# A change to a kernel

A Trainium2 kernel in Tile for eight cores. Each change is traced through the code before it is run; then its result is given, and at the end why.

## The inputs

From the reference program:

~~~python
D_MODEL = 2048
BATCH = 1
SEQ = 256
DEPTH = 2
HEAD_DIM = 128
HA = 8
GA = 2
RA = HA // GA
HB = 8
WIN = 128
BLK = 128
GRID_W = 64
NA_KH = 8
NA_KW = 16
ROT_DIM = HEAD_DIM // 4
ROPE_THETA = 500000.0
D_FF = 5632
CONV_W = 3
EPS = 1e-6
NEG_INF = -1e30
QA_W = HA * HEAD_DIM
KA_W = GA * HEAD_DIM
QB_W = HB * HEAD_DIM
IN_SIZES = (QA_W, KA_W, KA_W, QB_W, QB_W, QB_W, D_MODEL, D_MODEL)
IN_COLS = QA_W + 2 * KA_W + 3 * QB_W + 2 * D_MODEL
kernel_name = "hybrid_window_gqa_neighbourhood_convffn_adaln"
_drawn_inputs = setup_float32
def setup_float32(seed: int = 0) -> dict:
    key = jax.random.key(0)
    ks = jax.random.split(key, 22)
    def nrm(k, shape, scale):
        return jax.random.normal(k, shape, jnp.float32) * scale
    L, D = DEPTH, D_MODEL
    return {
        "x": nrm(ks[0], (BATCH, SEQ, D), 1.0),
        "c": nrm(ks[1], (BATCH, D), 1.0),
        "ada_w": nrm(ks[2], (L, D, 6 * D), 0.5 * D ** -0.5),
        "ada_b": nrm(ks[3], (L, 6 * D), 0.02),
        "norm_mix": 1.0 + nrm(ks[4], (L, D), 0.05),
        "norm_ffn": 1.0 + nrm(ks[5], (L, D), 0.05),
        "w_in": nrm(ks[6], (L, D, IN_COLS), D ** -0.5),
        "qn_a": 1.0 + nrm(ks[7], (L, HEAD_DIM), 0.05),
        "kn_a": 1.0 + nrm(ks[8], (L, HEAD_DIM), 0.05),
        "qn_b": 1.0 + nrm(ks[9], (L, HEAD_DIM), 0.05),
        "kn_b": 1.0 + nrm(ks[10], (L, HEAD_DIM), 0.05),
        "sink_a": nrm(ks[11], (L, HA), 1.0),
        "rel_bias_b": nrm(ks[12], (L, HB, 2 * NA_KH - 1, 2 * NA_KW - 1), 0.5),
        "w_proj_a": nrm(ks[13], (L, QA_W, D), QA_W ** -0.5),
        "w_proj_b": nrm(ks[14], (L, QB_W, D), QB_W ** -0.5),
        "w_out": nrm(ks[15], (L, D, D), D ** -0.5),
        "w_up": nrm(ks[16], (L, D, 2 * D_FF), D ** -0.5),
        "conv_w": nrm(ks[17], (L, CONV_W, 2 * D_FF), CONV_W ** -0.5),
        "conv_b": nrm(ks[18], (L, 2 * D_FF), 0.02),
        "w_down": nrm(ks[19], (L, D_FF, D), D_FF ** -0.5),
    }
def setup_float32(seed=0):
    import zlib
    import numpy as np
    out = dict(_drawn_inputs(seed))
    spreads = {}
    factors = {'norm_mix': 8.0,
     'qn_a': 8.0,
     'kn_a': 8.0,
     'qn_b': 8.0,
     'kn_b': 8.0,
     'sink_a': 8.0,
     'conv_b': 7.016}
    for name, (base, spread) in spreads.items():
        noise = np.random.default_rng([zlib.crc32(name.encode()), seed]).standard_normal(out[name].shape)
        drawn = base * np.exp(spread * noise) if base else spread * noise
        out[name] = __import__('jax').numpy.asarray(drawn.astype(out[name].dtype))
    for name, factor in factors.items():
        out[name] = (out[name] * factor).astype(out[name].dtype)
    return out
def setup_inputs():
    return {k: jnp.asarray(v).astype(jnp.bfloat16) for k, v in setup_float32(0).items()}
~~~

## The kernel

This version passes the check below.

~~~python
from collections import deque
import ml_dtypes
import numpy as np
import concourse.bass as bass
import concourse.tile as tile
from concourse import mybir
A = mybir.AluOpType
AF = mybir.ActivationFunctionType
F32 = mybir.dt.float32
F32R = mybir.dt.float32r
F16 = mybir.dt.float16
U16 = mybir.dt.uint16
BF = mybir.dt.bfloat16
X = mybir.AxisListType.X
ENG = mybir.EngineType
ALL = [list(range(8))]
EPS = 1e-6
NEG = -1e30
FF = 5632
FC = 704
HALF = ((0, 128), (128, 128))
CONV = ((0, 127), (127, 129))
def input_shard_spec():
    c8 = ("core_a", "core_b", "hbm")
    return {
        "norm_mix": (None, c8),
        "norm_ffn": (None, c8),
        "w_proj_a": (None, None, c8),
        "w_proj_b": (None, None, c8),
        "w_out": (None, None, c8),
        "w_down": (None, c8, None),
    }
def _tables():
    p = np.arange(128)
    ident = np.eye(128)
    rot = np.zeros((128, 32))
    for i in range(16):
        rot[i + 16, i] = -1.0
        rot[i, i + 16] = 1.0
    pos = np.arange(256)
    inv = np.float32(500000.0) ** (-np.arange(0, 32, 2, dtype=np.float32) / np.float32(32))
    ang = (pos[None, :].astype(np.float32) * inv[:, None].astype(np.float32)).astype(np.float64)
    trig = np.zeros((2, 32, 2, 256))
    trig[:, :, 0] = 1.0
    for h in range(2):
        trig[0, 16 * h:16 * h + 16, 0] = np.cos(ang)
        trig[0, 16 * h:16 * h + 16, 1] = np.sin(ang)
    k = np.arange(256)
    mask = np.zeros((2, 128, 2, 256))
    for t in range(2):
        q = 255 - (p + 128 * t)
        mask[0, :, t] = np.where(np.abs(q[:, None] - k[None, :]) <= 128, 0.0, NEG)
        start = np.clip(q % 64 - 8, 0, 48)[:, None]
        kc = (k % 64)[None, :]
        mask[1, :, t] = np.where((kc >= start) & (kc < start + 16), 0.0, NEG)
    flag = np.zeros((2, 128, 2))
    flag[0, :, 0] = 1.0
    flag[1, :, 1] = 1.0
    f32 = np.concatenate([ident, rot], axis=1).astype(np.float32)
    b16 = np.concatenate([ident, ident[::-1]], axis=1).astype(ml_dtypes.bfloat16)
    return f32, b16, trig.reshape(2, 32, 512).astype(np.float32), mask.reshape(2, 128, 512).astype(ml_dtypes.bfloat16), \
        flag.astype(np.float32)
def kernel(tc, ins, outs):
    nc = tc.nc
    out = outs[0]
    nc.scalar.preload_act_table_set("natural_log_exp_and_others")
    pid = nc.sync.partition_id()
    apid = nc.scalar.partition_id()
    ppid = nc.tensor.partition_id()
    f_np, b_np, trig_np, mask_np, flag_np = _tables()
    mm = nc.tensor.matmul
    act = nc.scalar.activation
    V = nc.vector
    with tc.sbuf_pool(name="const", bufs=1) as cp, tc.sbuf_pool(name="wts", bufs=1) as wp, \
            tc.sbuf_pool(name="work", bufs=1) as sp, tc.psum_pool(name="ps", bufs=1) as pp, \
            tc.tile_pool(name="dr", bufs=1, space=bass.MemoryType.DRAM) as dp, \
            tc.manual_schedule():
        def bank(tag="a", bufs=5):
            return pp.tile([128, 512], F32, name="pt_" + tag, tag=tag, bufs=bufs)
        def small():
            return bank("s", 2)
        def work(shape, dt, tag, bufs=2):
            return sp.tile(list(shape), dt, name=tag, tag=tag, bufs=bufs)
        def const(shape, dt, name):
            return cp.tile(list(shape), dt, name=name)
        dmas = []
        def load(dst, src, depth=3):
            d = nc.sync.dma_start(out=dst, in_=src)
            if len(dmas) >= depth:
                tc.add_manual_dep(d.ins, dmas[-depth].ins.name,
                                  mybir.DependencyInfo(mybir.DependencyClass.Sync, mybir.DependencyReason.DATA),
                                  reason="queue depth")
            dmas.append(d)
        fillers = deque()
        def fill(n):
            while n > 0 and fillers:
                try:
                    next(fillers[0])
                    n -= 1
                except StopIteration:
                    fillers.popleft()
        def drain(g):
            while g in fillers:
                fill(1)
        def filler(g):
            fillers.append(g)
            return g
        r128 = const([8, 128], BF, "r128")
        rc16 = const([16, 128], BF, "rc16")
        cb = const([128, 256], BF, "cb")
        cf = const([128, 160], F32, "cf")
        r256 = const([16, 256], BF, "r256")
        r704 = work([8, 2, FC], BF, "aT", 1)
        trig = const([32, 2, 256], F32, "trig")
        flag = const([128, 2], F32, "flag")
        maskt = work([128, 512], BF, "PT", 2)
        snk = const([1, 4], BF, "snk")
        tabpad = work([15, 4, 128], BF, "P", 2)
        tabd = dp.tile([15, 4, 128], BF, name="tabd")
        xb = work([128, 2, 256], BF, "P", 2)
        def ada_tile():
            return wp.tile([128, 8, 256], BF, name="ada", tag="ada", bufs=4)
        D = nc.scalar.dma_start
        D(out=rc16[:], in_=ins["c"][0].rearrange("(k p) -> k p", p=128))
        D(out=cb[:], in_=nc.inline_tensor(b_np, name="tab_b")[:, :])
        xs_in = []
        for t in range(2):
            xw = ada_tile()
            xv = xw[:].rearrange("p k c -> p (k c)")
            for h in range(2):
                load(xv[:, 1024 * h:1024 * h + 1024], ins["x"][0, 128 * t:128 * t + 128, 1024 * h:1024 * h + 1024])
            xs_in.append(xv)
        mods = {}
        adaw = {}
        def ada_load(l, parts):
            for part in parts:
                for h in range(2):
                    w = ada_tile()
                    for q in range(2):
                        k0 = 8 * h + 4 * q
                        load(w[:, 4 * q:4 * q + 4, :],
                             ins["ada_w"][l][128 * k0:128 * k0 + 512, bass.ds(pid * 256 + part * 2048, 256)].rearrange(
                                 "(k p) c -> p k c", p=128))
                    adaw[l, part, h] = w
        ada_load(0, (1, 0))
        for l in range(2):
            D(out=r256[6 * l:6 * l + 6, :],
              in_=ins["ada_b"][l].rearrange("(s c) -> s c", s=6)[:, bass.ds(apid * 256, 256)])
        D(out=r256[12:14, :], in_=ins["norm_mix"][:, :])
        D(out=r256[14:16, :], in_=ins["norm_ffn"][:, :])
        D(out=cf[:], in_=nc.inline_tensor(f_np, name="tab_f")[:, :])
        V.memset(tabpad[:], 0.0)
        ones = const([128, 128], F32, "ones")
        onesr = const([128, 128], F32R, "onesr")
        onesb = const([1, 128], BF, "onesb")
        epsc = const([128, 1], F32, "epsc")
        ident16 = const([128, 128], F16, "ident16")
        V.memset(ones[:], 1.0)
        V.tensor_copy(onesr[:], ones[:])
        V.memset(onesb[:], 1.0)
        V.memset(epsc[:], EPS)
        ident, rot = cf[:, 0:128], cf[0:32, 128:160]
        identb, revb = cb[:, 0:128], cb[:, 128:256]
        V.tensor_copy(ident16[:], identb)
        cs = const([128, 16], F32, "cs")
        cr = const([128, 16], F32, "cr")
        csb = const([128, 16, 2], BF, "csb")
        ps = small()
        mm(ps[:, 0:16], rc16[:], identb[0:16, 0:16], start=True, stop=True)
        V.tensor_copy(cr[:], ps[:, 0:16])
        act(cs[:], cr[:], AF.Exp, scale=-1.0)
        act(cs[:], cs[:], AF.Ln, bias=1.0)
        act(cs[:], cs[:], AF.Exp, scale=-1.0)
        V.tensor_tensor(cs[:], cs[:], cr[:], A.mult)
        V.tensor_copy(csb[:, :, 0], cs[:])
        V.tensor_tensor(csb[:, :, 1], cs[:], csb[:, :, 0], A.subtract)
        sq0 = const([128, 2], F32, "sq0")
        junk = work([128, 2, 2048], BF, "H", 2)
        act(junk[:, 0, :], xs_in[0], AF.Square, accum_out=sq0[:, 0:1])
        V.scalar_tensor_tensor(junk[:, 1, :], xs_in[1], 1.0, xs_in[1], A.mult, A.mult, accum_out=sq0[:, 1:2])
        def rows_of(tot, blocks, want_inv=True):
            nb = len(blocks)
            L = work([128, 2], F32, "nl")
            act(L[:, 0:nb], tot, AF.Ln, bias=epsc[:], scale=1.0 / 2048)
            res = []
            for s in (-0.5, 0.5):
                c = work([128, 2], F32, "nc_%d" % (s > 0))
                act(c[:, 0:nb], L[:, 0:nb], AF.Exp, scale=s)
                res.append(c)
            return res
        def bcast(ps, off, col, blocks):
            o = off
            for b, m in enumerate(blocks):
                if m == 1:
                    mm(ps[:, o:o + 1], ones[0:1, :], col[0:1, b:b + 1], start=True, stop=True)
                else:
                    dg = work([128, 128], F32, "diag")
                    V.tensor_scalar(dg[0:m, 0:m], ident[0:m, 0:m], col[0:m, b:b + 1], None, A.mult)
                    mm(ps[:, o:o + m], ones[0:m, :], dg[0:m, 0:m], start=True, stop=True)
                o += m
        pre = work([128, 256], F32, "pre")
        ipre = work([128, 256], F32, "ipre")
        rc, ic = rows_of(sq0[:], (128, 128))
        xT = work([128, 2, 256], F32, "xT")
        g1all = const([128, 8, 4], F32, "g1all")
        def modcol(l):
            if l not in mods:
                mods[l] = work([128, 6, 2], F32, "mod")
            return mods[l]
        def ada_gen(l, part, extra=None):
            mod = modcol(l)
            s = bank("ada", 1)
            n = 0
            for k in range(16):
                w = adaw[l, part, k // 8]
                for j in range(2):
                    mm(s[:, 2 * j:2 * j + 2], w[:, k % 8, 128 * j:128 * j + 128], csb[:, k, :],
                       start=k == 0 and j == 0, stop=k == 15 and j == 1)
                    n += 1
                    if n % 5 == 0:
                        yield
            sv = s[:, 0:4].rearrange("p (j h) -> p j h", h=2)
            V.tensor_tensor(mod[:, part, :], sv[:, :, 0], p256[:, :, 6 * l + part], A.add)
            V.tensor_tensor(mod[:, part, :], sv[:, :, 1], mod[:, part, :], A.add)
            yield
        def gfac(l, part, base):
            g = work([128, 2], F32, "gfac")
            V.tensor_scalar(g[:], modcol(l)[:, part, :], 1.0, None, A.add)
            V.tensor_tensor(g[:], g[:], p256[:, :, base + l], A.mult)
            return g
        def gather(dst, src, sem_pattern="R p f -> S p R f", how="repeat"):
            with tc.collective(replica_groups=ALL, shared_outs=[dst[:]], sems=1) as cc:
                inc = cc.remote_dma_broadcast_einops(dst[:], src[:], remote_sem=cc.sems[0], **{how: sem_pattern})
                cc.wait_inc(cc.sems[0], inc, acquire=[dst[:]])
        psr = small()
        bcast(psr, 0, rc, (128, 128))
        rs0 = work([128, 256], F32, "post", 2)
        V.tensor_copy(rs0[:], psr[:, 0:256])
        V.tensor_scalar(pre[:], rs0[:], 1.0, None, A.min)
        bcast(psr, 256, ic, (128, 128))
        V.tensor_scalar(ipre[:], psr[:, 256:512], 1.0, None, A.max)
        p256 = const([128, 2, 16], F32, "p256")
        ps = small()
        for j in range(2):
            mm(ps[:, 16 * j:16 * j + 16], r256[:, 128 * j:128 * j + 128], identb[0:16, 0:16], start=True, stop=True)
        V.tensor_copy(p256[:].rearrange("p a b -> p (a b)"), ps[:, 0:32])
        for _ in ada_gen(0, 1):
            pass
        xn = []
        for g in range(8):
            if g == 4:
                for _ in ada_gen(0, 0):
                    pass
                g0 = gfac(0, 1, 12)
                gsh = const([128, 4], F32, "gsh")
                V.tensor_copy(gsh[:, 0:2], g0[:])
                V.tensor_copy(gsh[:, 2:4], modcol(0)[:, 0, :])
                gather(g1all, gsh)
            ps = bank()
            for j in range(2):
                for t in range(2):
                    k = 2 * g + j
                    mm(ps[:, 256 * j + 128 * t:256 * j + 128 * t + 128], xs_in[t][:, 128 * k:128 * k + 128], identb,
                       start=True, stop=True)
            if g % 2 == 0:
                xn.append(work([128, 4, 256], F32, "ag", 5))
            V.tensor_tensor(xn[-1][:, 2 * (g % 2):2 * (g % 2) + 2, :], ps[:].rearrange("p (j t) -> p j t", j=2),
                            rs0[:].unsqueeze(1).broadcast_to([128, 2, 256]), A.mult)
        brev = work([128, 4, 2, 256], BF, "ag", 5)
        S = nc.sync.dma_start
        def small_loads():
            for i, n in enumerate(("qn_a", "kn_a", "qn_b", "kn_b")):
                S(out=r128[2 * i:2 * i + 2, :], in_=ins[n][:, :])
            S(out=flag[:], in_=nc.inline_tensor(flag_np, name="tab_flag")[bass.ds(pid // 4, 1)].rearrange("o p f -> (o p) f"))
            S(out=xb[:], in_=ins["x"][0, :, bass.ds(pid * 256, 256)].rearrange("(t p) c -> p t c", p=128))
            for l in range(2):
                S(out=tabpad[:, 2 * l:2 * l + 2, 48:79],
                  in_=ins["rel_bias_b"][l, bass.ds((pid % 4) * 2, 2)].rearrange("h r c -> r h c"))
            S(out=snk[:].rearrange("o (l h) -> o l h", l=2),
              in_=ins["sink_a"][:, bass.ds((pid % 4) * 2, 2)].unsqueeze(0))
            S(out=trig[:].rearrange("p a t -> p (a t)"),
              in_=nc.inline_tensor(trig_np, name="tab_trig")[bass.ds(pid // 4, 1)].rearrange("o p f -> (o p) f"))
            S(out=maskt[:], in_=nc.inline_tensor(mask_np, name="tab_mask")[bass.ds(pid // 4, 1)].rearrange("o p f -> (o p) f"))
            for l in range(2):
                S(out=r704[3 * l:3 * l + 3],
                  in_=ins["conv_w"][l].rearrange("t (h c) -> t h c", h=2)[:, :, bass.ds(pid * FC, FC)])
            S(out=r704[6:8], in_=ins["conv_b"][:, :].rearrange("l (h c) -> l h c", h=2)[:, :, bass.ds(pid * FC, FC)])
            S(out=tabd[:], in_=tabpad[:])
            for i in range(4):
                for rt in range(4):
                    src = bass.AP(tabd.tensor, tabd[:].offset + (4 + rt) * 512 + 128 * i, [[1, 64], [512, 4], [1, 64]])
                    S(out=brev[64 * (rt % 2):64 * (rt % 2) + 64, i, rt // 2, :].rearrange("p (i c) -> p i c", i=4), in_=src)
        koff = [((ppid + 6) // 8) * ((ppid * -1 + 11) // 8), (ppid + 6) // 8]
        def ring(shape):
            return wp.tile(list(shape), BF, name="ring", tag="ring", bufs=12)
        def load_kc(dst, src, nk):
            for h in range(0, nk, 4):
                load(dst[:, h:h + 4, :], src[128 * h:128 * h + 512].rearrange("(k p) c -> p k c", p=128))
        def load_layer(l):
            w = {}
            f, r4 = pid // 4, pid % 4
            W = ins["w_in"][l]
            offs = (pid * 256 + f * 512, f * 1536 + f * r4 * 256 + 1024, f * 2304 + f * r4 * 256 + 1280,
                    pid * 256 + 4608, pid * 256 + 6656)
            for n, o in zip(("q", "k", "v", "ga", "gb"), offs):
                w[n] = ring([128, 16, 256])
                load_kc(w[n], W[:, bass.ds(o, 256)], 16)
            if l == 0:
                small_loads()
            ada_load(l, (2, 3))
            w["pr"] = ring([128, 16, 256])
            for b, n in enumerate(("w_proj_a", "w_proj_b")):
                load_kc(w["pr"][:, 8 * b:8 * b + 8, :], ins[n][l], 8)
            w["o"] = ring([128, 16, 256])
            load_kc(w["o"], ins["w_out"][l], 16)
            ada_load(l, (4,))
            up = []
            for g in range(2):
                for h in range(2):
                    t = ring([128, 16, 256])
                    load_kc(t, ins["w_up"][l][:, bass.ds(pid * FC + h * FF + 256 * g, 256)], 16)
                    up.append(t)
            for kh in range(2):
                t = ring([128, 8, 384])
                for h in range(2):
                    load_kc(t[:, :, 192 * h:192 * h + 192],
                            ins["w_up"][l][1024 * kh:1024 * kh + 1024, bass.ds(pid * FC + h * FF + 512, 192)], 8)
                up.append(t)
            w["up"] = up
            ada_load(l, (5,))
            dn = []
            for i in range(3):
                t = ring([128, 2, 2048])
                for a in range(2):
                    n = 64 if i + a == 3 else 128
                    for c in range(2):
                        load(t[0:n, a, 1024 * c:1024 * c + 1024],
                             ins["w_down"][l][256 * i + 128 * a:256 * i + 128 * a + n, 1024 * c:1024 * c + 1024])
                dn += [t[:, 0, :], t[:, 1, :]]
            w["dn"] = dn
            if l == 0:
                ada_load(1, (1, 0))
            return w
        def send_norm(x, t0, n, g, sh):
            nb = 1 if n <= 128 else 2
            msg = work([128, 2 * n + 2 * nb + 2], U16, "msg", 2)
            sq = work([128, 2, n], F32R, "w1", 4)
            act(sq[:], x[:, :, t0:t0 + n], AF.Square)
            if n % 128:
                V.memset(msg[:, 2 * n:2 * n + 2 * nb].bitcast(F32), 0.0)
            for j in range(2):
                V.scalar_tensor_tensor(msg[:, j * n:j * n + n].bitcast(F16), x[:, j, t0:t0 + n], g[:, j:j + 1], pre[:, t0:t0 + n],
                                       A.mult, A.mult)
            V.tensor_copy(msg[:, 2 * n + 2 * nb:2 * n + 2 * nb + 2].bitcast(F16), sh)
            s = small()
            for b in range(nb):
                m = min(128, n - 128 * b)
                for j in range(2):
                    mm(s[0:m, b:b + 1], sq[:, j, 128 * b:128 * b + m].bitcast(F32), ones[:, 0:1], start=j == 0, stop=j == 1)
            for b in range(nb):
                m = min(128, n - 128 * b)
                V.tensor_copy(msg[0:m, 2 * n + 2 * b:2 * n + 2 * b + 2].bitcast(F32), s[0:m, b:b + 1])
            R = work([128, 8, 2 * n + 2 * nb + 2], U16, "ag", 5)
            gather(R, msg)
            return R
        def recv_norm(R, H, t0, n, npre, nipre):
            nb = 1 if n <= 128 else 2
            blocks = [min(128, n - 128 * b) for b in range(nb)]
            tot = work([128, 2], F32, "tot")
            V.tensor_reduce(tot[:, 0:nb], R[:, :, 2 * n:2 * n + 2 * nb].bitcast(F32).rearrange("p r b -> p b r"), X, A.add)
            shf = work([128, 8, 2], F32, "shf")
            V.tensor_copy(shf[:], R[:, :, 2 * n + 2 * nb:2 * n + 2 * nb + 2].bitcast(F16))
            rc, ic = rows_of(tot[:, 0:nb], blocks)
            psr = small()
            bcast(psr, 0, rc, blocks)
            post = work([128, 256], F32, "post", 2)
            V.tensor_tensor(post[:, 0:n], psr[:, 0:n], ipre[:, t0:t0 + n], A.mult)
            for r in range(8):
                V.tensor_tensor(H[:, 2 * r:2 * r + 2, t0:t0 + n], R[:, r, 0:2 * n].bitcast(F16).rearrange("p (j t) -> p j t", j=2),
                                post[:, 0:n].unsqueeze(1).broadcast_to([128, 2, n]), A.mult)
                for j in range(2):
                    dst = H[:, 2 * r + j, t0:t0 + n]
                    if j:
                        act(dst, dst, AF.Identity, bias=shf[:, r, j:j + 1])
                    else:
                        V.tensor_scalar(dst, dst, shf[:, r, j:j + 1], None, A.add)
            if npre is not None:
                V.tensor_scalar(npre[:, t0:t0 + n], psr[:, 0:n], 1.0, None, A.min)
                ps2 = small()
                bcast(ps2, 0, ic, blocks)
                V.tensor_scalar(nipre[:, t0:t0 + n], ps2[:, 0:n], 1.0, None, A.max)
        def sigmoid(dst, src):
            e = work(src.shape, F32, "w2", 4)
            act(e[:], src, AF.Exp, scale=-1.0)
            act(e[:], e[:], AF.Ln, bias=1.0)
            act(dst, e[:], AF.Exp, scale=-1.0)
        pend = None
        for l in range(2):
            w = load_layer(l)
            H = work([128, 16, 256], F16, "H", 2)
            Qb, Kb = bank(), bank()
            if l == 0:
                HL = work([128, 16, 256], F16, "H", 2)
                for k in range(16):
                    h32 = work([128, 256], F32, "w1", 4)
                    act(h32[:], xn[k // 4][:, k % 4, :], AF.Identity, bias=g1all[:, k // 2, 2 + k % 2:3 + k % 2],
                        scale=g1all[:, k // 2, k % 2:k % 2 + 1])
                    V.tensor_copy(H[:, k, :], h32[:])
                    V.tensor_tensor(HL[:, k, :], h32[:], H[:, k, :], A.subtract)
                    for i in range(2):
                        for bk, wt in ((Qb, w["q"]), (Kb, w["k"])):
                            for s_, src in enumerate((H, HL)):
                                mm(bk[:, 256 * i:256 * i + 256], wt[:, k, 128 * i:128 * i + 128], src[:, k, :],
                                   start=k == 0 and i == 0 and s_ == 0, stop=k == 15 and i == 1 and s_ == 1)
            else:
                npre, nipre = work([128, 256], F32, "pre"), work([128, 256], F32, "ipre")
                for p, (t0, n) in enumerate(CONV):
                    recv_norm(pend[p], H, t0, n, npre, nipre)
                    for k in range(16):
                        for i in range(2):
                            for bk, wt in ((Qb, w["q"]), (Kb, w["k"])):
                                mm(bk[:, 256 * i + t0:256 * i + t0 + n], wt[:, k, 128 * i:128 * i + 128], H[:, k, t0:t0 + n],
                                   start=k == 0 and i == 0 and p == 0, stop=k == 15 and i == 1 and p == 1)
                pre, ipre = npre, nipre
            if l == 0:
                ps = small()
                mm(ps[:, 0:8], r128[:], identb[0:8, 0:8], start=True, stop=True)
                mm(ps[:, 8:12], onesb[0:1, :], snk[:], start=True, stop=True)
                pc = const([128, 12], F32, "pc")
                V.tensor_copy(pc[:], ps[:, 0:12])
                qkg = const([128, 4], F32, "qkg")
                V.tensor_scalar(qkg[:], pc[:, 0:4], flag[:, 0:1], None, A.mult)
                V.scalar_tensor_tensor(qkg[:], pc[:, 4:8], flag[:, 1:2], qkg[:], A.mult, A.add)
                V.tensor_scalar(qkg[:, 0:2], qkg[:, 0:2], float(128 ** -0.5), None, A.mult)
                snkc = const([128, 4], F32, "snkc")
                nflag = const([128, 1], F32, "nflag")
                V.tensor_scalar(nflag[:], flag[:, 1:2], NEG, None, A.mult)
                V.tensor_scalar(snkc[:], pc[:, 8:12], flag[:, 0:1], nflag[:], A.mult, A.add)
                cw = const([128, 11, 8], F32, "cw")
                ps = small()
                for i in range(4):
                    for h in range(2):
                        n = 8 * (2 * i + h)
                        mm(ps[:, n:n + 8], r704[:, h, 128 * i:128 * i + 128], identb[0:8, 0:8], start=True, stop=True)
                mm(ps[:, 64:72], r704[:, 0, 512:640], identb[0:8, 0:8], start=True, stop=True)
                mm(ps[:, 80:88], r704[:, 1, 576:704], identb[0:8, 0:8], start=True, stop=True)
                mm(ps[:, 88:96], r704[:, 1, 448:576], identb[0:8, 0:8], start=True, stop=True)
                mm(ps[0:64, 72:80], r704[:, 0, 640:704], identb[0:8, 0:8], start=True, stop=True)
                cwf = cw[:].rearrange("p a b -> p (a b)")
                V.tensor_copy(cwf[:, 0:72], ps[:, 0:72])
                V.tensor_copy(cwf[:, 80:88], ps[:, 80:88])
                V.tensor_copy(cwf[0:64, 72:80], ps[0:64, 72:80])
                V.tensor_copy(cwf[64:128, 72:80], ps[64:128, 88:96])
                ps = bank()
                for j in range(2):
                    for t in range(2):
                        mm(ps[:, 256 * j + 128 * t:256 * j + 128 * t + 128], xb[:, t, 128 * j:128 * j + 128], identb,
                           start=True, stop=True)
                act(xT[:].rearrange("p j t -> p (j t)"), ps[:], AF.Copy)
                bmask = const([128, 4, 2, 256], BF, "bmask")
                for i in range(4):
                    V.scalar_tensor_tensor(bmask[:, i].rearrange("p t k -> p (t k)"), brev[:, i].rearrange("p t k -> p (t k)"),
                                           flag[:, 1:2], maskt[:], A.mult, A.add)
            v = work([128, 2, 256], F16, "v", 1)
            G = [work([128, 2, 256], F16, "gate%d" % j, 1) for j in range(2)]
            def v_gen():
                ps = bank()
                for k in range(16):
                    for t in range(2):
                        mm(ps[:, 256 * t:256 * t + 256], H[:, k, 128 * t:128 * t + 128], w["v"][:, k, :],
                           start=k == 0 and t == 0, stop=k == 15 and t == 1)
                        yield
                V.tensor_copy(v[:].rearrange("p t c -> p (t c)"), ps[:])
                yield
            def gate_gen(j):
                ps = bank()
                for k in range(16):
                    for b, n in enumerate(("ga", "gb")):
                        mm(ps[:, 256 * b:256 * b + 256], w[n][:, k, 128 * j:128 * j + 128], H[:, k, :],
                           start=k == 0 and b == 0, stop=k == 15 and b == 1)
                        yield
                sigmoid(G[j][:].rearrange("p b t -> p (b t)"), ps[:])
                yield
            vg = filler(v_gen())
            for j in range(2):
                filler(gate_gen(j))
            for part in (2, 3, 4):
                filler(ada_gen(l, part))
            def qk_ss(bk):
                sq = work([128, 512], F32R, "w2", 4)
                act(sq[:], bk[:], AF.Square)
                return sq
            def qk_norm(bk, s2, c):
                rr = work([128, 512], F32, "w2", 4)
                act(rr[:], s2[:], AF.Ln, bias=epsc[:], scale=1.0 / 128)
                act(rr[:], rr[:], AF.Exp, scale=-0.5)
                qn = work([128, 512], F32, "qn", 2)
                V.scalar_tensor_tensor(qn[:], bk[:], qkg[:, c:c + 1], rr[:], A.mult, A.mult)
                return qn
            def qk_rot(qn, s3):
                q3 = qn[0:32].rearrange("p (h t) -> p h t", h=2)
                t = work([32, 2, 256], F32, "w2", 4)
                bc = lambda a: a.unsqueeze(1).broadcast_to([32, 2, 256])
                V.tensor_tensor(t[:], s3[0:32].rearrange("p (h t) -> p h t", h=2), bc(trig[:, 1, :]), A.mult)
                V.tensor_tensor(q3, q3, bc(trig[:, 0, :]), A.mult)
                V.tensor_tensor(q3, q3, t[:], A.add)
                qh = work([128, 512], F16, "qh", 2)
                V.tensor_copy(qh[:], qn[:])
                ql = None
                if l == 0:
                    ql = work([128, 512], F16, "ql", 2)
                    V.tensor_tensor(ql[:], qn[:], qh[:], A.subtract)
                return qh, ql
            sqs = [qk_ss(Qb), qk_ss(Kb)]
            fill(5)
            ss = []
            for i in range(2):
                s = small()
                mm(s[:], onesr[:], sqs[i][:], start=True, stop=True)
                ss.append(s)
                fill(4)
            qns = [qk_norm(Qb, ss[0], l), qk_norm(Kb, ss[1], 2 + l)]
            fill(14)
            qk = []
            for i in range(2):
                s = small()
                mm(s[0:32, :], rot, qns[i][0:32, :], start=True, stop=True)
                fill(8)
                qk.append(qk_rot(qns[i], s))
            drain(vg)
            (qh, ql), (kh, kl) = qk
            fill(14)
            prods = [(qh, kh)] if l else [(qh, kh), (qh, kl), (ql, kh)]
            def scores(t):
                S = bank()
                for i in range(2):
                    dst = S[:, 256 * i:256 * i + 256]
                    mm(dst, revb, bmask[:, 2 * l + i, 1 - t, :], start=True, stop=False)
                    for z, (a_, b_) in enumerate(prods):
                        mm(dst, a_[:, 256 * i + 128 * t:256 * i + 128 * t + 128], b_[:, bass.ds(koff[i] * 256, 256)],
                           start=False, stop=z == len(prods) - 1)
                m = work([128, 2], F32, "mx")
                V.tensor_reduce(m[:], S[:].rearrange("p (t k) -> p t k", t=2), X, A.max)
                V.tensor_tensor(m[:], m[:], snkc[:, 2 * l:2 * l + 2], A.max)
                nm = work([128, 2], F32, "nm")
                V.tensor_scalar(nm[:], m[:], -1.0, None, A.mult)
                es = work([128, 2], F32, "es")
                V.tensor_tensor(es[:], snkc[:, 2 * l:2 * l + 2], m[:], A.subtract)
                sm = work([128, 2], F32, "sm")
                P = work([128, 512], F16, "P")
                for i in range(2):
                    act(P[:, 256 * i:256 * i + 256], S[:, 256 * i:256 * i + 256], AF.Exp, bias=nm[:, i:i + 1],
                        accum_out=sm[:, i:i + 1])
                act(es[:], es[:], AF.Exp)
                V.tensor_tensor(sm[:], sm[:], es[:], A.add)
                V.reciprocal(sm[:], sm[:])
                for i in range(2):
                    V.tensor_scalar(P[:, 256 * i:256 * i + 256], P[:, 256 * i:256 * i + 256], sm[:, i:i + 1], None, A.mult)
                return P
            def transp(P):
                ps = bank()
                for i in range(2):
                    for kt in range(2):
                        c = 256 * i + 128 * kt
                        mm(ps[:, c:c + 128], P[:, c:c + 128], ident16[:], start=True, stop=True)
                PT = work([128, 512], F16, "PT", 2)
                V.tensor_copy(PT[:], ps[:])
                return PT
            def attend(PT):
                ps = bank()
                for i in range(2):
                    for kt in range(2):
                        mm(ps[:, 128 * i:128 * i + 128], v[:, kt, bass.ds(koff[i] * 128, 128)],
                           PT[:, 256 * i + 128 * kt:256 * i + 128 * kt + 128], start=kt == 0, stop=kt == 1)
                o = work([128, 256], F16, "snd", 2)
                V.tensor_copy(o[:], ps[:, 0:256])
                O = work([128, 8, 256], F16, "ag", 5)
                gather(O, o)
                return O
            P0 = scores(0)
            fill(4)
            P1 = scores(1)
            fill(14)
            T0 = transp(P0)
            fill(6)
            O = [attend(T0)]
            T1 = transp(P1)
            fill(6)
            O.append(attend(T1))
            fill(12)
            M = []
            for t in range(2):
                m = work([128, 2, 128], F16, "snd", 2)
                for j in range(2):
                    ps = bank()
                    for b in range(2):
                        for q in range(8):
                            mm(ps[:, 128 * b:128 * b + 128], w["pr"][:, 8 * b + q, 128 * j:128 * j + 128],
                               O[t][:, 4 * b + q // 2, 128 * (q % 2):128 * (q % 2) + 128], start=q == 0, stop=q == 7)
                    y = work([128, 2, 128], F32, "w1", 4)
                    V.tensor_tensor(y[:], ps[:, 0:256].rearrange("p (b t) -> p b t", b=2), G[j][:, :, 128 * t:128 * t + 128],
                                    A.mult)
                    V.tensor_tensor(m[:, j, :], y[:, 0, :], y[:, 1, :], A.add)
                r = work([128, 8, 256], F16, "ag", 5)
                gather(r, m[:].rearrange("p j t -> p (j t)"))
                M.append(r)
            fill(1000)
            g2 = gfac(l, 4, 14)
            x1 = work([128, 2, 256], F32, "xT")
            HF = []
            for t, (t0, n) in enumerate(HALF):
                ps = bank()
                for k in range(16):
                    for j in range(2):
                        mm(ps[:, 128 * j:128 * j + 128], w["o"][:, k, 128 * j:128 * j + 128],
                           M[t][:, k // 2, 128 * (k % 2):128 * (k % 2) + 128], start=k == 0 and j == 0,
                           stop=k == 15 and j == 1)
                for j in range(2):
                    V.scalar_tensor_tensor(x1[:, j, t0:t0 + n], ps[:, 128 * j:128 * j + 128], modcol(l)[:, 2, j:j + 1],
                                           xT[:, j, t0:t0 + n], A.mult, A.add)
                HF.append(send_norm(x1, t0, n, g2, modcol(l)[:, 3, :]))
            filler(ada_gen(l, 5))
            fill(1000)
            H2 = work([128, 16, 256], F16, "H", 2)
            npre, nipre = work([128, 256], F32, "pre"), work([128, 256], F32, "ipre")
            aT = work([128, 6, 256], BF, "aT", 1)
            def conv(src, ch, d):
                tap = lambda z: cw[:, ch, 3 * l + z:3 * l + z + 1]
                act(d, src, AF.Identity, bias=cw[:, ch, 6 + l:7 + l], scale=tap(1))
                V.scalar_tensor_tensor(d[:, 1:256], src[:, 0:255], tap(0), d[:, 1:256], A.mult, A.add)
                V.scalar_tensor_tensor(d[:, 0:255], src[:, 1:256], tap(2), d[:, 0:255], A.mult, A.add)
            def silu(src, m):
                sg = work([128, 256], F32, "w1", 4)
                act(sg[0:m], src, AF.Exp, scale=-1.0)
                act(sg[0:m], sg[0:m], AF.Ln, bias=1.0)
                act(sg[0:m], sg[0:m], AF.Exp, scale=-1.0)
                V.tensor_tensor(sg[0:m], sg[0:m], src, A.mult)
                return sg
            def gated(ps, i):
                cv = work([128, 2, 256], F32, "w2", 4)
                for h in range(2):
                    conv(ps[:, 256 * h:256 * h + 256], 2 * i + h, cv[:, h, :])
                sg = silu(cv[:, 0, :], 128)
                V.tensor_tensor(aT[:, i, :], sg[:], cv[:, 1, :], A.mult)
            bks = [bank(), bank()]
            for t, (t0, n) in enumerate(HALF):
                recv_norm(HF[t], H2, t0, n, npre, nipre)
                for k in range(16):
                    for i, ps in enumerate(bks):
                        for h in range(2):
                            c = 256 * h + t0
                            mm(ps[:, c:c + n], w["up"][h][:, k, 128 * i:128 * i + 128], H2[:, k, t0:t0 + n],
                               start=k == 0 and h == 0 and t == 0, stop=k == 15 and h == 1 and t == 1)
            for i, ps in enumerate(bks):
                gated(ps, i)
            for i in range(2):
                ps = bank()
                for h in range(2):
                    for k in range(16):
                        mm(ps[:, 256 * h:256 * h + 256], w["up"][2 + h][:, k, 128 * i:128 * i + 128], H2[:, k, :],
                           start=k == 0, stop=k == 15)
                gated(ps, 2 + i)
            ps, psc = bank(), bank()
            for q in range(3):
                dst = ps[:, 256 * q:256 * q + 256] if q < 2 else psc[:, 0:256]
                for k in range(16):
                    mm(dst, w["up"][4 + k // 8][:, k % 8, 128 * q:128 * q + 128], H2[:, k, :], start=k == 0, stop=k == 15)
            cab = work([128, 2, 256], F32, "w2", 4)
            cc_ = work([128, 2, 256], F32, "w2", 4)
            conv(ps[:, 0:256], 8, cab[:, 0, :])
            conv(ps[:, 256:512], 9, cab[:, 1, :])
            sa = silu(cab[:, 0, :], 128)
            sb = silu(cab[0:64, 1, :], 64)
            conv(psc[:, 0:256], 10, cc_[:, 0, :])
            vt = work([128, 256], F32, "w1", 4)
            V.tensor_copy(vt[0:64], cab[64:128, 1, :])
            V.tensor_copy(vt[64:128], cc_[0:64, 0, :])
            V.tensor_copy(cc_[0:64, 1, :], cc_[64:128, 0, :])
            V.tensor_tensor(aT[:, 4, :], sa[:], vt[:], A.mult)
            V.tensor_tensor(aT[0:64, 5, :], sb[0:64], cc_[0:64, 1, :], A.mult)
            pre, ipre = npre, nipre
            x2 = work([128, 2, 256], F32, "xT")
            xT = x2
            if l == 0:
                for part in (1, 0):
                    filler(ada_gen(1, part))
                fill(1000)
                g3 = gfac(1, 1, 12)
                Ds = []
                def down(t):
                    t0, n = CONV[t]
                    Dt = work([128, 8, 2 * n], BF, "ag", 5)
                    def part(ps, r, ks):
                        for k in ks:
                            m = 128 if k < 5 else 64
                            for j in range(2):
                                mm(ps[:, n * j:n * j + n], w["dn"][k][0:m, 256 * r + 128 * j:256 * r + 128 * j + 128],
                                   aT[0:m, k, t0:t0 + n], start=k == 0 and j == 0, stop=k == 5 and j == 1)
                        if ks[-1] == 5:
                            if r % 2:
                                act(Dt[:, r, :], ps[:, 0:2 * n], AF.Copy)
                            else:
                                V.tensor_copy(Dt[:, r, :], ps[:, 0:2 * n])
                    lead = 4 if t == 0 else 0
                    bks = [bank() for _ in range(lead)]
                    for r in range(lead):
                        part(bks[r], r, (0, 1, 2, 3))
                    for r in range(8):
                        if r < lead:
                            part(bks[r], r, (4, 5))
                        else:
                            part(bank(), r, range(6))
                        yield
                    E = work([128, 8, 2 * n], BF, "ag", 5)
                    gather(E, Dt, "R p S f -> S p R f", "rearrange")
                    Ds.append(E)
                def finish(t):
                    t0, n = CONV[t]
                    ps = bank()
                    for r in range(8):
                        mm(ps[:, 0:2 * n], identb, Ds[t][:, r, :], start=r == 0, stop=r == 7)
                    for j in range(2):
                        V.scalar_tensor_tensor(x2[:, j, t0:t0 + n], ps[:, n * j:n * j + n], modcol(l)[:, 5, j:j + 1],
                                               x1[:, j, t0:t0 + n], A.mult, A.add)
                    return send_norm(x2, t0, n, g3, modcol(1)[:, 0, :])
                for _ in down(0):
                    pass
                for i, _ in enumerate(down(1)):
                    if i == 6:
                        pend = [finish(0)]
                pend.append(finish(1))
            else:
                Es = []
                for j in range(2):
                    Dt = work([128, 8, 256], BF, "ag", 5)
                    bks = [bank() for _ in range(4)]
                    for ks in ((0, 1, 2, 3), (4, 5)):
                        for i, ps in enumerate(bks):
                            for k in ks:
                                m = 128 if k < 5 else 64
                                for z in range(2):
                                    c = 256 * (2 * i + z) + 128 * j
                                    mm(ps[:, 256 * z:256 * z + 256], w["dn"][k][0:m, c:c + 128], aT[0:m, k, :],
                                       start=k == 0 and z == 0, stop=k == 5 and z == 1)
                            if ks[-1] == 5:
                                dst = Dt[:, 2 * i:2 * i + 2, :].rearrange("p a t -> p (a t)")
                                if i % 2:
                                    act(dst, ps[:], AF.Copy)
                                else:
                                    V.tensor_copy(dst, ps[:])
                    E = work([128, 8, 256], BF, "ag", 5)
                    gather(E, Dt, "R p S f -> S p R f", "rearrange")
                    Es.append(E)
                for j in range(2):
                    ps = bank()
                    for r in range(8):
                        mm(ps[:, 0:256], identb, Es[j][:, r, :], start=r == 0, stop=r == 7)
                    V.scalar_tensor_tensor(x2[:, j, :], ps[:, 0:256], modcol(l)[:, 5, j:j + 1], x1[:, j, :], A.mult, A.add)
                    ps = bank()
                    for t in range(2):
                        mm(ps[:, 128 * t:128 * t + 128], x2[:, j, 128 * t:128 * t + 128], ident, start=True, stop=True)
                    fin = work([128, 256], BF, "snd", 2)
                    V.tensor_copy(fin[:], ps[:, 0:256])
                    F = work([128, 8, 256], BF, "ag", 5)
                    gather(F, fin)
                    for t in range(2):
                        nc.sync.dma_start(
                            out=out[0, 128 * t:128 * t + 128, :].rearrange("p (r j c) -> p r j c", r=8, j=2)[:, :, j, :],
                            in_=F[:, :, 128 * t:128 * t + 128])
~~~

## The check

Each version is built for the chip and then run in the instruction-level simulator with its race detector on. The run must end, and the outputs must be finite and agree with the reference within bounds. A version can fail by a data race, a semaphore race, a deadlock, NaN or inf, wrong values, a read of memory that it has not written, or a refusal by the build. The simulator fills memory that was never written with NaN and refuses most reads of bytes that still belong to an earlier tile. Tile gives a tile its slot at its first write; tiles of one tag take their slots in the order in which the code first writes them, while other ready work may be reordered; a deadlock over slots is found when the kernel is built.

## Change 1, to the kernel above

~~~diff
--- before.py
+++ after.py
@@ -84,7 +84,7 @@
         def const(shape, dt, name):
             return cp.tile(list(shape), dt, name=name)
         dmas = []
-        def load(dst, src, depth=3):
+        def load(dst, src, depth=4):
             d = nc.sync.dma_start(out=dst, in_=src)
             if len(dmas) >= depth:
                 tc.add_manual_dep(d.ins, dmas[-depth].ins.name,
@@ -305,15 +305,16 @@
             for n, o in zip(("q", "k", "v", "ga", "gb"), offs):
                 w[n] = ring([128, 16, 256])
                 load_kc(w[n], W[:, bass.ds(o, 256)], 16)
+                if n in ("v", "gb"):
+                    ada_load(l, (2,) if n == "v" else (3,))
             if l == 0:
                 small_loads()
-            ada_load(l, (2, 3))
             w["pr"] = ring([128, 16, 256])
             for b, n in enumerate(("w_proj_a", "w_proj_b")):
                 load_kc(w["pr"][:, 8 * b:8 * b + 8, :], ins[n][l], 8)
             w["o"] = ring([128, 16, 256])
             load_kc(w["o"], ins["w_out"][l], 16)
-            ada_load(l, (4,))
+            ada_load(l, (4, 5))
             up = []
             for g in range(2):
                 for h in range(2):
@@ -327,7 +328,6 @@
                             ins["w_up"][l][1024 * kh:1024 * kh + 1024, bass.ds(pid * FC + h * FF + 512, 192)], 8)
                 up.append(t)
             w["up"] = up
-            ada_load(l, (5,))
             dn = []
             for i in range(3):
                 t = ring([128, 2, 2048])
@@ -482,9 +482,10 @@
                 sigmoid(G[j][:].rearrange("p b t -> p (b t)"), ps[:])
                 yield
             vg = filler(v_gen())
+            filler(ada_gen(l, 2))
             for j in range(2):
                 filler(gate_gen(j))
-            for part in (2, 3, 4):
+            for part in (3, 4):
                 filler(ada_gen(l, part))
             def qk_ss(bk):
                 sq = work([128, 512], F32R, "w2", 4)
~~~

### Trace

1. The hunks, in order.
 - `load(... depth=4)`: each weight DMA on the sync queue now depends on the fourth-last load instead of the third-last. No buffers change.
 - `load_layer`: the part 2 `ada` tiles are loaded after "v" and those of part 3 after "gb" (pool tag `ada`, 4 slots).
 - Part 5 is loaded beside part 4, ahead of the `w_up` tiles; its old call is removed.
 - Filler queue: `ada_gen(l, 2)` (PSUM tag `ada`, 1 bank) moves between `vg` and the two `gate_gen` fillers. The later list becomes `(3, 4)`.

2. Does depth 4 lose an ordering that data needs? The manual dependency carries reason "queue depth"; readers of each tile are still ordered through Tile's own tracking of the written tile. The Trainium skill's DMA page warns that issue order is not completion order, but no consumer here relies on that. Four loads in flight share no destination, so this closes.

3. Do the `ada` slots still turn over? First-write order for l=0 is x0, x1, part 1 (2 tiles), part 0 (2), part 2 (2), part 3 (2), part 4 (2), part 5 (2), then layer 1's parts 1 and 0. That order is the same as before, since only other tags lie between.
 - Part 2 takes the slots of part 1, released by `ada_gen(0, 1)` before the g loop. Part 3 takes those of part 0, released after `ada_gen(0, 0)` at g == 4.
 - Part 4 waits for `ada_gen(l, 2)`, which needs part 2's load and, for the matmuls ahead of it, loads that also stand before part 4's.
 - Part 5 waits for `ada_gen(l, 3)`, and the `w_up` loads queue behind it. `ada_gen(l, 3)` is emitted at the latest by the `fill(1000)` before `g2`. What precedes it needs `w["pr"]`, loaded earlier; `w["o"]` is also loaded before part 5. No load waits for a consumer of `w_up`, so no cycle appears.

4. Is part 2's modulation affected? `modcol(l)[:, 2, ...]` is read in the `x1` update after `fill(1000)`. `ada_gen(l, 2)` now finishes earlier. The single `ada` bank is still first written in the order 2, 3, 4, 5. This closes.

5. Moving a filler forward changes what the fixed `fill(n)` counts reach. Steps per generator:
 - `v_gen`: 16 × 2 yields, plus one after the copy, gives 33.
 - `gate_gen`: 16 × 2 yields, plus one after `sigmoid(G[j][:]...)`, gives 33. The sigmoid runs on the 33rd `next`.
 - `ada_gen`: 32 matmuls with a yield at n = 5, 10, 15, 20, 25, 30, plus a final one, gives 7.
 An exhausted generator costs nothing, since `StopIteration` only pops it.

6. Steps issued before `G` is read: `fill(5)` = 5; two `fill(4)` = 13; `fill(14)` = 27; two `fill(8)` = 43. `drain(vg)` adds none, because `vg` is popped at the 34th step. Then `fill(14)` = 57, `fill(4)` = 61, `fill(14)` = 75, two `fill(6)` = 87, `fill(12)` = 99. The queue is empty on entering the layer, because earlier `fill(1000)` calls emptied it.

7. Before the change the order was v 33, gate 0 to 66, gate 1 to 99. The 99th step is exactly the one that emits gate 1's sigmoid. After the change: v to 33, `ada_gen(l, 2)` to 40, gate 0 to 73, gate 1 would need 106. At 99, `gate_gen(1)` has taken 26 of 33 steps: its matmuls reach k = 12, and its sigmoid has not been emitted.

8. Does any line complete gate 1 before its reader? The loop after `fill(12)` runs t = 0, j = 0, reading `G[0]`, which is written. Then j = 1 executes `V.tensor_tensor(y[:], ps[:, 0:256]..., G[j][:, :, 128 * t:128 * t + 128], A.mult)` with `G[1]`. No `drain` names the gate fillers; only `fill(1000)` after both t trips finishes gate 1. So in l = 0 the tile `gate1`, allocated with one slot, is read at t = 0 and t = 1 before any instruction writes it. Tile follows accesses in the order the code makes them, so the later sigmoid becomes a write after read and cannot supply the data.

9. Bank pressure: gate 1's open bank leaves four of tag `a` for the M loop, whose banks are released by the multiplication. No slot cycle arises there.

10. The forecast: the loads, slots and PSUM banks hold, but the seven extra steps push gate 1's sigmoid behind its consumer on every schedule. The first failure expected is the read of the unwritten `gate1` tile in layer 0. A build refusal of a tile read without a slot, or NaN downstream, is the less likely form of the same fault.

Verdict before the run: it reads memory that it has not written, or goes out of bounds (chance of passing: 3 in 100).

### Result

The version read memory that it had not written, or went out of bounds.

~~~text
concourse.bass_interp.WorkerFailure: Worker process crashed during simulation: 1 (exit code 1), 2 (exit code 1), 3 (exit code 1), 4 (exit code 1), 5 (exit code 1), 6 (exit code 1), 7 (exit code 1), 8 (exit code 1)
Worker 1 raised RuntimeError: Attempt to read data for sbuf tensor gate1_736 (id: 109) accessed memory that's uninitialized
(The other workers' errors are in this exception's `raised`, and on stderr.)
~~~

## Trying a fix

Steps 7 and 8 found this fault: worker 1's uninitialized sbuf tensor `gate1_736` is `G[1]`, whose sigmoid needs step 106 while `fill(12)` stops at 99. The repair must emit it before the `M` loop; draining that generator does so without another exact count.

~~~diff
--- before.py
+++ after.py
@@ -484,6 +484,5 @@
             vg = filler(v_gen())
             filler(ada_gen(l, 2))
-            for j in range(2):
-                filler(gate_gen(j))
+            gates = [filler(gate_gen(j)) for j in range(2)]
             for part in (3, 4):
                 filler(ada_gen(l, part))
@@ -589,5 +588,5 @@
             fill(6)
             O.append(attend(T1))
-            fill(12)
+            drain(gates[1])
             M = []
             for t in range(2):
~~~

From step 87 the drain emits the 19 steps left to gate 1, sigmoid included, before either read of `G[1]`, in both layers. Popping the exhausted generator also emits the first step of `ada_gen(l, 3)`; its tiles load before `w["pr"]` and its PSUM bank follows part 2's, so no slot cycle is expected. The reordered loads and depth 4 have not run past this fault and carry the remaining risk, judged small. Chance of passing: 90 in 100.

The patched version passed the check.

The run confirms that the gate 1 sigmoid now precedes its readers, and that the reordered loads, the moved `ada_gen(l, 2)` and depth 4 pass together; none was tested alone, and the patched version was not run on a chip. The drain cures the fault. It gives up a little deferral: gate 1's last seven steps and the first of part 3 are emitted ahead of the `M` loop. The code shows no second place to mend.

## Why change 1 failed

The rule comes from the code: `fill(n)` emits at most n generator steps in queue order, whatever the generators, and finishes a particular one only if those steps reach its end. In the passing kernel v, gate 0 and gate 1 took exactly the steps that the fills supply before the `M` loop, so the bare count was the sole protection of the read, with no step to spare.

A chip would be harmed too (not run): the multiplication precedes the sigmoid in the code, so it would use whatever bytes lie in that slot.

The trace in hindsight. The forecast was right, for the real cause. Steps 5 to 8 decided it, and the recount agrees with their numbers.

One false reason in step 6: "because earlier `fill(1000)` calls emptied it". In layer 0 no `fill(1000)` precedes the fillers; the queue is empty there because nothing had been queued. The conclusion stands. Step 3 also gives a false reason, "No load waits for a consumer of `w_up`": each layer writes 16 `ring` tiles into 12 slots, so later `ring` loads of layer 1 wait for layer 0's `w_up` matmuls. Those loads stand behind layer 0's part 5 and `w_up` loads in the queue, so that step's finding of no cycle stands too. Its slot assignment does not fit the code's order either: x and part 1 fill the four `ada` slots, and `ada_gen(0, 0)` at `g == 4` comes before the last reads of x, so part 0 has to take the slots of part 1. Part 2 and part 3 then take those that part 0 and x leave. All of these are released by the end of the `g` loop, so the slots still turn over.

The result settles step 10's doubt about a build refusal: the program was built, and the simulator stopped at the read. It named no deadlock, and the patched version keeps the moved loads and depth of steps 2 and 3 and passes, which holds only for that check.

To carry over. When a generator is inserted into a queue that is advanced by fixed step counts, recount the steps up to each consumer of a later generator's output, and look for a drain that names that generator.
